# A change to a kernel

A Trainium2 kernel in Tile. Each change is traced through the code before it is run; then its result is given, and at the end why.

## The inputs

From the reference program:

~~~python
D_MODEL = 1024
BATCH = 1
SEQ = 256
DEPTH = 2
CTX_LEN = 256
GRID_W = 64
EPS = 1e-6
F32 = jnp.float32
HY_WIDTH = D_MODEL // 2
HY_ORDER = 2
HY_IN = (HY_ORDER + 1) * HY_WIDTH
HY_SHORT = 3
HY_BANDS = 16
HY_EMB = 2 * HY_BANDS + 1
HY_HIDDEN = 64
HY_DECAY_SLOW = -math.log(1e-2) / 1.5
HY_DECAY_FAST = -math.log(1e-2) / 0.3
HEAD_DIM = 64
N_Q_HEADS = (D_MODEL // 2) // HEAD_DIM
N_KV_HEADS = N_Q_HEADS // 4
Q_PER_KV = N_Q_HEADS // N_KV_HEADS
ATTN_WIDTH = N_Q_HEADS * HEAD_DIM
KV_WIDTH = N_KV_HEADS * HEAD_DIM
IN_EVEN = HY_IN + ATTN_WIDTH + 2 * KV_WIDTH
MIX_EVEN = HY_WIDTH + ATTN_WIDTH
ROPE_THETA = 10000.0
Q_BLOCK = 128
D_FF = 256 * ((8 * D_MODEL // 3 + 255) // 256)
S5_WIDTH = D_MODEL
S5_GROUP = 16
S5_GROUPS = S5_WIDTH // S5_GROUP
S5_STATE = 64
S5_DT_MIN = 1e-3
S5_DT_MAX = 1e-1
N_EXPERTS = 8
TOP_K = 2
D_FF_EXPERT = 7 * D_MODEL // 2
N_EVEN = (DEPTH + 1) // 2
N_ODD = DEPTH // 2
kernel_name = 'hybrid_hyena_gqa_s5_moe_dit'
~~~

The reference program's inputs, by name, type and shape:

~~~text
x: float32 [1, 256, 1024]
c: float32 [1, 1024]
ctx: float32 [1, 256, 1024]
c_ctx: float32 [1024]
ada_w: float32 [2, 1024, 6144]
ada_b: float32 [2, 6144]
norm_mix_pre: float32 [2, 1024]
norm_mix_post: float32 [2, 1024]
norm_ffn_pre: float32 [2, 1024]
norm_ffn_post: float32 [2, 1024]
ev_w_in: float32 [1, 1024, 2304]
ev_hy_conv_w: float32 [1, 3, 1536]
ev_hy_conv_b: float32 [1, 1536]
ev_hy_f_w1: float32 [1, 33, 64]
ev_hy_f_b1: float32 [1, 64]
ev_hy_f_w2: float32 [1, 64, 64]
ev_hy_f_b2: float32 [1, 64]
ev_hy_f_wout: float32 [1, 64, 2048]
ev_hy_freq: float32 [1, 64]
ev_hy_skip: float32 [1, 2, 512]
ev_q_norm: float32 [1, 64]
ev_k_norm: float32 [1, 64]
ev_w_out: float32 [1, 1024, 1024]
ev_ffn_w_gate: float32 [1, 1024, 2816]
ev_ffn_w_up: float32 [1, 1024, 2816]
ev_ffn_w_down: float32 [1, 2816, 1024]
od_w_in: float32 [1, 1024, 1024]
od_s5_lambda_re: float32 [1, 2, 64, 64]
od_s5_lambda_im: float32 [1, 2, 64, 64]
od_s5_log_step: float32 [1, 2, 64]
od_s5_b_re: float32 [1, 2, 64, 64, 16]
od_s5_b_im: float32 [1, 2, 64, 64, 16]
od_s5_c_re: float32 [1, 2, 64, 16, 64]
od_s5_c_im: float32 [1, 2, 64, 16, 64]
od_s5_d: float32 [1, 1024]
od_glu_w_a: float32 [1, 1024, 1024]
od_glu_w_b: float32 [1, 1024, 1024]
od_router: float32 [1, 1024, 8]
od_moe_w_gate: float32 [1, 8, 1024, 3584]
od_moe_w_up: float32 [1, 8, 1024, 3584]
od_moe_w_down: float32 [1, 8, 3584, 1024]
~~~

## The kernel

This version passes the check below. Parts that the changes do not touch are left out, as marked.

~~~python
import math
from contextlib import ExitStack
import numpy as np
import concourse.bass as bass
import concourse.tile as tile
from concourse import mybir
F32 = mybir.dt.float32
F32R = mybir.dt.float32r
BF16 = mybir.dt.bfloat16
I32 = mybir.dt.int32
AF = mybir.ActivationFunctionType
OP = mybir.AluOpType
AX = mybir.AxisListType
PSUM = bass.MemoryType.PSUM
P = 128
D = 1024
KD = D // P
TOK = 512
# ... lines 19 to 21 left out
NE = 8
FFE = 3584
def build(tc, A, out, stages=("s0", "mix0", "ffn0", "mix1", "moe"), dbg=None):
    nc = tc.nc
    V, S, G, T, SY = nc.vector, nc.scalar, nc.gpsimd, nc.tensor, nc.sync
    dbg = dbg or {}
    es = ExitStack()
    def open_pool(st, name, bufs=1, space=None, side=None):
# ... lines 30 to 36 left out
    hp = open_pool(es, "hp")
# ... lines 38 to 41 left out
    W_ = {"first": []}
# ... lines 43 to 45 left out
        W_["ring"] = [lambda: W_["p"].tile([P, 2048], F32, tag="w", name="w", bufs=raw)] * raw
    open_w(es, "wp", 4, 4)
    apool = open_pool(es, "ada", side="right")
    def bank(name, tag="b", n=None):
        return W_["ps"].tile([P, 512], F32, tag=tag, name=name, bufs=n or W_["n"])
    def fbank(name):
        return psf.tile([P, 512], F32, tag="f", name=name, bufs=1)
# ... lines 53 to 69 left out
    ident = cpk[:, 0:128]
    ones = cpk[:, 128:256]
    tri = cpk[:, 256:384]
    iota = cpk[:, 384:512]
    rope = cpk[:, 512:640].rearrange("p (t f) -> p t f", t=2)
    psel = cpk[:, 640:648]
    cnd = hp.tile([32, P], F32, tag="hH", name="cnd")
# ... lines 77 to 80 left out
    for i, nm in enumerate(("ev_hy_freq", "ev_hy_f_b1", "ev_hy_f_b2")):
        S.dma_start(cnd[16 + i:17 + i, :].rearrange("o (h c) -> o h c", h=2),
                    A[nm].unsqueeze(1).to_broadcast([1, 2, 64]))
    rows = hp.tile([P, P], F32, tag="hL", name="rows")
# ... lines 85 to 100 left out
    def prow(r, n, src, w=P):
# ... lines 102 to 114 left out
    def more_raw(*tiles):
        ts = [lambda t=t: t for t in tiles]
        W_["ring"] += ts
        return ts
    def kload(w2d, k0, c0, n):
        nk = 2048 // n
        w = raw_tile()
        SY.dma_start(w.rearrange("p (k c) -> p k c", k=nk),
                     w2d[k0 * P:(k0 + nk) * P, c0:c0 + n].rearrange("(k p) c -> p k c", p=P))
        return w
    def eload(W, e, k0, c0, n):
        if isinstance(e, int):
            return kload(W[e], k0, c0, n)
        nk = 2048 // n
        w = raw_tile()
        SY.dma_start(w.rearrange("p (k c) -> p k c", k=nk),
                     W[bass.ds(e, 1), k0 * P:(k0 + nk) * P, c0:c0 + n].rearrange("o (k p) c -> p (o k) c", p=P))
        return w
# ... lines 133 to 142 left out
        def get(o, n):
            h, l = hl[o // 1024]
            o %= 1024
            return h[:, o:o + n], l[:, o:o + n]
        return get
    def mm3(b, aH, aL, bH, bL, start, stop):
        T.matmul(b, aH, bH, start=start, stop=False)
        T.matmul(b, aL, bH, start=False, stop=False)
        T.matmul(b, aH, bL, start=False, stop=stop)
    def sqrt_table(after):
        d = sm.tile([P, 1], F32, tag="sqt", name="sqt")
        S.activation(d, after, AF.Sqrt, scale=0.0, bias=epsc)
    def split_to(h, l, src, eng=None):
        S.activation(h, src, AF.Copy)
        (eng or V).tensor_tensor(l, src, h.bitcast(F32), op=OP.subtract)
# ... lines 158 to 161 left out
        S.activation(q, ss, AF.Sqrt, scale=inv_n, bias=epsc if bias is None else bias)
        V.tensor_scalar(v, ss, inv_n, EPS if bias is None else bias, OP.mult, OP.add)
        V.reciprocal(y, q)
        V.tensor_tensor(q, y, y, op=OP.mult)
# ... lines 166 to 174 left out
        cs = slice(p * 2 * D, (p + 1) * 2 * D)
# ... lines 176 to 193 left out
        V.tensor_tensor(rb, b, rb, op=OP.add)
# ... lines 195 to 209 left out
    def gate_rows(layer, chunk, tp, streams=(0, 1)):
# ... lines 211 to 220 left out
        return [pool.tile([P, KD, TOK], F32R, tag=t_, name=t_) for t_ in ("hH", "hL")]
    def prenorm(t, x_, xs, mod, h2, tp, perm=False):
        hH, hL = h2
# ... lines 224 to 226 left out
        S.activation(sq, x_, AF.Square, accum_out=ss)
# ... lines 228 to 230 left out
        Gc, sh = mod()
# ... lines 232 to 256 left out
    def prenorm_all(mod, h2, tp, perm=False):
# ... lines 258 to 262 left out
    def boundary(t, x_, b2, rowg, mod, h2, tp, perm=False, store=None):
# ... lines 264 to 269 left out
    def token_major(hH, hL, W, c0, cb_=None, gets=None):
# ... lines 271 to 283 left out
    def xload(tp, ts=(0, 1, 2, 3)):
        xr = tp.tile([P, len(ts), D], F32, tag="xr", name="xr")
# ... lines 286 to 288 left out
    def xstore(xr, i, ts=(0, 1, 2, 3)):
# ... lines 290 to 292 left out
    def postnorm(x_, b2, rowg, tp, ss=None, tmt=None, out_=None, eng=None):
# ... lines 294 to 311 left out
    def sumsq(b, tp, tag="psq", n=1):
        ss = sm.tile([P, 1], F32, tag="qss", name="qss", bufs=4)
        sq = tp.tile([P, 512], BF16, tag=tag, name="psq", bufs=n)
        S.activation(sq, b, AF.Square, accum_out=ss)
        return ss
    NG = 64
# ... lines 318 to 332 left out
    def s5_prep():
        with tc.tile_pool(name="s5c", bufs=1) as pc_, ExitStack() as es5:
            PEt = pc_.tile([P, 3, NG, 8], F32, name="PEt")
            PFt = pc_.tile([P, 3, NG, 8], F32, name="PFt")
            co = pc_.tile([P, 2, NG], F32, name="co")
# ... lines 338 to 343 left out
                bb = pc_.tile([P, 2, 8, 16], F32, tag="bb", name="bb", bufs=2)
# ... lines 345 to 439 left out
            pb_ = es5.enter_context(tc.tile_pool(name="s5b", bufs=1))
# ... lines 441 to 495 left out
                    ks = pb_.tile([P, P], F32, tag="ks", name="ks")
# ... lines 497 to 535 left out
            hids[i] = hp.tile([P, 8, TOK], F32, tag=("hH", "hL")[i], name="hid")
# ... lines 537 to 543 left out
        V.tensor_tensor(hid(f), b, sg, op=OP.mult)
    def ffn_first(h2, tp, tag):
        hH, hL = h2
        banks = [[bank("gu", tag, 4) for f in range(2)] for W in range(2)]
        get = [wsplit(kload(W, 0, 0, 256)) for W in (Fg, Fu)]
# ... lines 549 to 607 left out
                h = fp.tile([P, 256], F32, tag="sh%d" % j, name="sh")
# ... lines 609 to 807 left out
            yH = hp.tile([P, KD, TOK], F32R, tag="hH", name="yH")
            yL = hp.tile([P, KD, TOK], F32R, tag="hL", name="yL")
# ... lines 810 to 903 left out
        hq = open_pool(esQ, "hq", side="right")
        op_ = open_pool(esD, "wo")
        open_ps(esD, "psD", 2)
        xr = xload(op_)
# ... lines 908 to 936 left out
    if "ffn0" in stages:
# ... lines 938 to 941 left out
        if "mix0" not in stages:
# ... lines 943 to 948 left out
            hq = open_pool(esQ, "hq", side="right")
# ... lines 950 to 952 left out
        gu = open_pool(es2, "gu")
# ... lines 954 to 960 left out
        for f2 in range(1, NFT // 2):
            sgs = []
            for W in (Fg, Fu):
                get = wsplit(kload(W, 0, f2 * 256, 256))
# ... lines 965 to 985 left out
        for p in range(2):
            xr = xload(dp, (2 * p, 2 * p + 1))
            bs = [[bank("dn", "dn", 4) for _ in range(2)] for t in range(2)]
            for f2 in range(NFT // 2):
                get = wsplit(kload(Fd, 2 * f2, 0, 1024))
# ... lines 991 to 1016 left out
        if "mix1" in stages:
            od0 = [wsplit(kload(A["od_w_in"][0], 4 * u, 0, 512), eng=G) for u in range(2)]
        n = 0
        while fill:
            step()
            n += 1
# ... lines 1023 to 1028 stand in the diff
        Gr, shr = mod_cols(1, 3, gffn1)
        Rm = cp.tile([P, KD, 32], F32, name="Rm")
        G.memset(Rm, 0.0)
        V.tensor_tensor(Rm[:, :, 0:NE], rt, Gr[:, :, 1:2].to_broadcast([P, KD, NE]), op=OP.mult)
        shB = tp.tile([P, KD, P], F32, tag="ct1", name="shB")
        V.tensor_copy(shB, shr[:, :, 1:2].to_broadcast([P, KD, P]))
        b = fbank("cr")
        for k in range(KD):
            T.matmul(b[:, 0:NE], shB[:, k, :], rt[:, k, :], start=(k == 0), stop=(k == KD - 1))
        crow = cp.tile([P, NE], F32, name="crow")
        V.tensor_copy(crow, b[:, 0:NE])
        R_.update(Rm=Rm, crow=crow, G=Gr[:, :, 1:2], sh=shr[:, :, 1:2])
    def route_setup(mp, tp, hf):
        hfS = hp.tile([P, 2, 2, D], F32R, tag="hH", name="hfS")
        R_.update(tp=tp, hf=hf, hfH=hfS[:, 0], hfL=hfS[:, 1])
# ... lines 1044 to 1049 stand in the diff
        tp, lg, rk, sel, posm = [R_[n] for n in ("tp", "lg", "rk", "sel", "posm")]
        xT = tp.tile([P, KD, P], F32, tag="xT", name="xT", bufs=2)
        for k4 in range(2):
            b = bank("xT", "y", 2)
            for k in range(4):
                T.transpose(b[:, k * P:(k + 1) * P], x_[:, (k4 * 4 + k) * P:(k4 * 4 + k + 1) * P], ident)
            o, i_ = xT[:, k4 * 4:k4 * 4 + 4, :], b.rearrange("p (k t) -> p k t", k=4)
# ... lines 1057 to 1062 left out
        S.activation(sq, x_, AF.Square, accum_out=ss)
        r = rsqrt_(ss, 1, 1.0 / D, "prs")
        b = bank("lg", "y", 2)
        for kk in range(2):
# ... lines 1067 to 1074 left out
        c1 = tp.tile([P, NE, NE], F32, tag="c1", name="c1", bufs=2)
        c2 = tp.tile([P, NE, NE], F32, tag="c2", name="c2", bufs=2)
        lo = lg[:, t, :].unsqueeze(1).to_broadcast(sh3)
        le = lg[:, t, :].unsqueeze(2).to_broadcast(sh3)
        V.tensor_tensor(c2, lo, le, op=OP.is_equal)
        V.tensor_tensor(c1, lo, le, op=OP.is_gt)
        V.tensor_tensor(c2, c2, R_["tie"], op=OP.mult)
        V.tensor_tensor(c1, c1, c2, op=OP.add)
        V.tensor_reduce(rk[:, t, :], c1, axis=AX.X, op=OP.add)
        V.tensor_scalar(sel[:, t, :], rk[:, t, :], 1.5, None, OP.is_lt)
        b = bank("pos", "y", 2)
        T.matmul(b[:, 0:NE], tri, sel[:, t, :], start=True, stop=(t == 0))
# ... lines 1087 to 1113 stand in the diff
            V.tensor_tensor(tq, lg, m[i], op=OP.mult)
            V.tensor_reduce(v[i], tq, axis=AX.X, op=OP.add)
        V.tensor_tensor(v[1], v[1], v[0], op=OP.subtract)
# ... lines 1117 to 1119 left out
        V.tensor_tensor(v[1], v[1], v[0], op=OP.mult)
        for i in range(2):
            V.tensor_tensor(m[i], m[i], v[i].to_broadcast([P, 2, NE]), op=OP.mult)
        V.tensor_tensor(R_["gate"], m[0], m[1], op=OP.add)
        b = fbank("cnt")
        for t in range(2):
# ... lines 1126 to 1142 stand in the diff
        one = tp.tile([P, n, n], F32, name="oone")
        V.scalar_tensor_tensor(one, rank.unsqueeze(1).to_broadcast(sh), 1.0,
                               iota[:, 0:n].unsqueeze(2).to_broadcast(sh), OP.add, OP.is_equal)
        def by_place(dst, src):
            q = scr("L")
            V.tensor_tensor(q, one, src.unsqueeze(1).to_broadcast(sh), op=OP.mult)
# ... lines 1149 to 1174 stand in the diff
            V.tensor_scalar(dst, src, g, sh, OP.mult, OP.add)
        else:
            S.activation(dst, src, AF.Identity, scale=g, bias=sh)
    def hd_tile():
        hds[0] ^= 1
        return apool.tile([P, 512], F32, tag=("adb", "adg")[hds[0]], name="hd")
    def moe_space():
        x1 = hp.tile([P, 2, 2048], F32, tag="hL", name="x1w")
        more_raw(x1[:, 0], x1[:, 1])
    def moe_first(sp, w0=()):
        r = W_["ring"]
        z = hq.tile([P, 2, 2048], F32, tag="hH", name="zw")
# ... lines 1187 to 1193 stand in the diff
        return split
    first, hds = {}, [0]
    esZ, es3, es6 = ExitStack(), ExitStack(), ExitStack()
    if "mix1" in stages:
        if "ffn0" not in stages:
            open_ps(es6, "psT", 4)
            fill.append(ada_pair(1, 0))
# ... lines 1201 to 1204 left out
            hq = open_pool(esQ, "hq", side="right")
# ... lines 1206 to 1210 left out
        mp = open_pool(es3, "m1")
        ax = mp.tile([P, 5, 2, NG, 2], F32, name="axl")
        some = more_raw(mp.tile([P, 2048], F32, name="rw"))
        S.dma_start(ax.rearrange("p l w g r -> p l w (g r)"), dA)
        U = []
        for h in range(2):
            U.append(mp.tile([P, 32 * 64 + 64], F32, tag="U%d" % h, name="U"))
            G.memset(U[h][:, 32 * 64:], 0.0)
        XS, St = {}, {}
        HG = NG // 2
# ... lines 1221 to 1225 left out
        def s5_in(h, cb_=None):
# ... lines 1227 to 1230 left out
            for q in range(4):
                b = bank("ut")
                for w in range(4):
                    gp = q * 4 + w
# ... lines 1235 to 1263 left out
        def s5_scan(h):
            gs = slice(h * HG, (h + 1) * HG)
# ... lines 1266 to 1346 left out
        GLU = ("od_glu_w_b", "od_glu_w_a")
# ... lines 1348 to 1358 left out
        XS[0] = hp.tile([P, 2, 32, HG, 2], F32, tag="hH", name="X0")
# ... lines 1360 to 1364 left out
        hw = hp.tile([P, 2, 2048], F32, tag="hL", name="hw")
        W_["first"] = [lambda: hw[:, 0], lambda: hw[:, 1]]
        s5_in(1, step)
        XS[1] = hp.tile([P, 2, 32, HG, 2], F32, tag="hL", name="X1")
        zS = hq.tile([P, 2, KD, 256], F32R, tag="hH", name="zS")
        sp = hq.tile([P, 2, 2048], F32, tag="hL", name="sp")
# ... lines 1371 to 1373 left out
        xw = hp.tile([P, 2, 2048], F32, tag="hH", name="xw")
# ... lines 1375 to 1408 left out
        moep = open_pool(esZ, "moe")
        xr = xload(moep, (2, 3))
# ... lines 1411 to 1434 left out
        get = [wsplit(kload(A[GLU[ab]][0], 4, 512, 512)) for ab in range(2)]
# ... lines 1436 to 1452 left out
    def overflow_expert(ei, rnd, op_, hq, m2, dP, hfH, hfL, acc, Wg, Wu, Wd, NC):
        pg = op_.tile([P, 4], F32, tag="pg", name="pg")
        SY.dma_start(pg, dP[rnd][bass.ds(ei, 1)].rearrange("o p c -> p (o c)"))
        s2 = m2.tile([P, 512], F32R, tag="mdH", name="s2", bufs=1)
        for t in range(2):
            V.tensor_scalar(s2[:, t * P:(t + 1) * P], iota, pg[:, t:t + 1], None, OP.is_equal)
        b = fbank("os")
        for t in range(2):
# ... lines 1461 to 1467 stand in the diff
                T.matmul(b[:, 0:P], src[:, t, k * P:(k + 1) * P], s2[:, t * P:(t + 1) * P],
                         start=(i == 0), stop=(i == 3))
            modulate(xg[:, k, 0:P], b[:, 0:P], k, True)
        def wdyn(W, k0, c0, n):
            nk = 2048 // n
            w = raw_tile()
            SY.dma_start(w.rearrange("p (k c) -> p k c", k=nk),
                         W[bass.ds(ei, 1), k0 * P:(k0 + nk) * P, c0:c0 + n].rearrange("o (k p) c -> p (o k) c", p=P))
            return w
        yb = [bank("oy", "yb") for _ in range(2)]
        for c in range(NC):
# ... lines 1479 to 1495 left out
            for u in range(2):
                w = wdyn(Wd, c * 4 + 2 * u, 0, 1024)
                for f2 in range(2):
                    f = 2 * u + f2
                    for h in range(2):
                        cs = slice(f2 * 1024 + h * 512, f2 * 1024 + (h + 1) * 512)
                        T.matmul(yb[h], hT[:, f * P:(f + 1) * P], w[:, cs], start=(c == 0 and f == 0),
                                 stop=(c == NC - 1 and f == 3))
        y = hq.tile([P, D], F32, tag="hL", name="oy")
        for h in range(2):
            V.tensor_copy(y[:, h * 512:(h + 1) * 512], yb[h])
        for t in range(2):
            for h in range(2):
                b = fbank("osc")
                cs = slice(h * 512, (h + 1) * 512)
                T.matmul(b, s2T[:, t * P:(t + 1) * P], y[:, cs], start=True, stop=True)
                V.scalar_tensor_tensor(acc[:, t, cs], b, pg[:, 2 + t:3 + t], acc[:, t, cs], OP.mult, OP.add)
    if "moe" in stages:
        es4 = ExitStack()
        if "mix1" not in stages:
# ... lines 1516 to 1520 left out
            moep = open_pool(esZ, "moe")
            xr = xload(moep, (2, 3))
            hq = open_pool(esQ, "hq", side="right")
            moe_space()
            sp = hq.tile([P, 2, 2048], F32, tag="hL", name="sp")
# ... lines 1526 to 1533 left out
        Wg, Wu, Wd = A["od_moe_w_gate"][0], A["od_moe_w_up"][0], A["od_moe_w_down"][0]
        mp = moep
        hfH, hfL, gate, posm, cnt = [R_[n] for n in ("hfH", "hfL", "gate", "posm", "cnt")]
        es3.close()
        es6.close()
        esA.close()
# ... lines 1540 to 1663 stand in the diff
                    b = bank("mht", "mt", 1)
                    for f in range(4):
                        T.transpose(b[:, f * P:(f + 1) * P], hd[:, f * P:(f + 1) * P], ident)
                    split_to(dH[:, j * 512:(j + 1) * 512], dL[:, j * 512:(j + 1) * 512], b)
                return dH, dL
            def down_big(s, c, dH, dL, yb):
                o, w = piece(c)
# ... lines 1671 to 1756 stand in the diff
            V.tensor_tensor(mxo, cnt[0:1, :], R_["cap"][0:1, :], op=OP.subtract)
            V.tensor_reduce(mxc, mxo, axis=AX.X, op=OP.max)
            V.tensor_scalar(mxc, mxc, 0.0, None, OP.max)
            V.tensor_copy(mxi, mxc)
            rv = nc.values_load(mxi[0:1, 0:1], min_val=0, max_val=2 * P)
            dP = [tc.dram_tile([NE, P, 4], F32, name="dP%d" % r) for r in range(2)]
            with tc.tile_pool(name="ovf", bufs=1) as op_:
                with tc.If(rv > 0):
                    for r in range(2):
                        pk = hq.tile([P, NE, 4], F32, tag="hL", name="pk")
                        V.tensor_tensor(pk[:, :, 0:2], posm.rearrange("p t e -> p e t"),
                                        R_["cap"].unsqueeze(2).to_broadcast([P, NE, 2]), op=OP.subtract)
                        if r:
# ... lines 1770 to 1780 stand in the diff
                postnorm(xr[:, t, :], [acc[:, t, 0:512], acc[:, t, 512:1024]], gfr, m2, None, tmt,
                         out[0, t * P:(t + 1) * P, :], G if t else V)
# ... lines 1783 to 1787 left out
def consts():
    L = 256
    f32 = np.float32
    pk = np.zeros((P, 648), f32)
# ... lines 1792 to 1803 left out
    tie = np.tile((e[None, :] < e[:, None]).astype(f32).reshape(1, 64), (P, 1))
# ... lines 1805 to 1809 left out
    fw = np.zeros((256, 512))
# ... lines 1811 to 1832 left out
_INS = ['x', 'c', 'ctx', 'c_ctx', 'ada_w', 'ada_b', 'norm_mix_pre', 'norm_mix_post', 'norm_ffn_pre',
# ... lines 1834 to 1839 left out
def kernel(**inputs):
# ... lines 1841 to 1844 left out
    src = {name: inputs[name] for name in _INS}
# ... lines 1846 to 1851 left out
    for i, (shape, dtype) in enumerate(_OUTS):
        dt = mybir.dt.from_np(np.dtype(dtype))
        outs.append(nc.dram_tensor(f"out_{i}_dram", shape, dt, kind="ExternalOutput").ap())
# ... lines 1855 to 1859 left out
~~~

## The check

Each version is built for the chip and then run in the instruction-level simulator with its race detector on. The run must end, and the outputs must be finite and agree with the reference within bounds. A version can fail by a data race, a semaphore race, a deadlock, NaN or inf, wrong values, a read of memory that it has not written, or a refusal by the build. The simulator fills memory that was never written with NaN and refuses most reads of bytes that still belong to an earlier tile. Tile gives a tile its slot at its first write; tiles of one tag take their slots in the order in which the code first writes them, while other ready work may be reordered; a deadlock over slots is found when the kernel is built.

## Change 1, to the kernel above

~~~diff
--- before.py
+++ after.py
@@ -1023,6 +1023,7 @@
             step(1, fill2)
         esE.close()
     R_, rr = {}, {}
+    ST = 1
     def route_operands(tp):
         rt = tp.tile([P, KD, NE], F32, name="rt")
         S.dma_start(rt, A["od_router"][0].rearrange("(k p) e -> p k e", p=P))
@@ -1044,6 +1045,7 @@
         for nm in ("lg", "rk", "sel", "gate", "posm"):
             R_[nm] = mp.tile([P, 2, NE], F32, name=nm)
         R_["cnt"] = mp.tile([P, NE], F32, name="cnt")
+        R_["rr"] = mp.tile([P, 2], F32, name="rr")
         R_["tie"] = mp.tile([P, NE, NE], F32, name="tie")
         S.dma_start(R_["tie"].rearrange("p a b -> p (a b)"), A["k_tie"])
     def route_tile(t, x_):
@@ -1087,27 +1089,27 @@
         if t:
             T.matmul(b[:, 0:NE], ones, sel[:, 0, :], start=False, stop=True)
         V.scalar_tensor_tensor(posm[:, t, :], b[:, 0:NE], 1.0, sel[:, t, :], OP.add, OP.mult)
-        rr[t] = r
+        rr[t] = R_["rr"][:, t:t + 1]
+        V.tensor_copy(rr[t], r)
     def route_rows(t, x_):
         for h in range(2):
             cs = slice(h * 512, (h + 1) * 512)
             hf = R_["hf"][:, t, cs]
             S.activation(hf, x_[:, cs], AF.Copy, scale=rr[t])
             split_to(R_["hfH"][:, t, cs], R_["hfL"][:, t, cs], hf, G)
-    def route_slots(tp, e2):
-        Sel = tp.tile([P, 2, 2, P], F32R, tag="Sel", name="Sel", bufs=1)
+    def place(t, s):
+        return R_["posm"][:, t, ST:ST + 1] if s == 0 else R_["posS"][:, t, s - 1:s]
+    def route_slots(tp, groups, n):
+        Sel = tp.tile([P, 2, n], F32R, tag="Sel", name="Sel", bufs=1)
         for t in range(2):
-            for e in range(2):
-                V.tensor_scalar(Sel[:, t, e, :], iota, place(t, e2 * 2 + e), None, OP.is_equal)
+            for s, p0, c0, w in groups:
+                V.tensor_scalar(Sel[:, t, c0:c0 + w], iota[:, p0:p0 + w], place(t, s), None, OP.is_equal)
         return Sel
-    def place(t, s):
-        return R_["posm"][:, t, s:s + 1] if s < 2 else R_["posS"][:, t, s - 2:s - 1]
-    def gate_of(t, s):
-        return R_["gate"][:, t, s:s + 1] if s < 2 else R_["gateS"][:, t, s - 2:s - 1]
     def route_gates(tp, m2):
         lg, rk, sel = R_["lg"], R_["rk"], R_["sel"]
         m = [tp.tile([P, 2, NE], F32, name="m%d" % i) for i in range(2)]
-        v = [m2.tile([P, 2, 1], F32, name="v%d" % i, bufs=1) for i in range(2)]
+        v2 = m2.tile([P, 2, 2, 1], F32, name="v2", bufs=1)
+        v = [v2[:, i] for i in range(2)]
         tq = tp.tile([P, 2, NE], F32, name="tq")
         for i in range(2):
             V.tensor_scalar(m[i], rk, float(i), None, OP.is_equal)
@@ -1126,17 +1128,24 @@
             T.matmul(b[:, 0:NE], ones, sel[:, t, :], start=(t == 0), stop=(t == 1))
         V.tensor_copy(R_["cnt"], b[:, 0:NE])
     def route_order(tp, room):
-        n = NE - 2
-        cnt, posm, gate = R_["cnt"], R_["posm"], R_["gate"]
+        n = NE - 1
+        m = n - ST
         sh = [P, n, n]
+        oth = {}
+        for nm in ("cnt", "posm", "gate"):
+            src = R_[nm] if nm != "cnt" else R_[nm].unsqueeze(1)
+            d = oth[nm] = tp.tile([P, src.shape[1], n], F32, name="o" + nm)
+            V.tensor_copy(d[:, :, 0:m], src[:, :, ST + 1:])
+            V.tensor_copy(d[:, :, m:], src[:, :, 0:ST])
+        cnt = oth["cnt"][:, 0]
         def scr(nm):
-            return room[:, 64 * "HL".index(nm):][:, 0:n * n].rearrange("p (a b) -> p a b", a=n)
+            return room["HL".index(nm)][:, 0:n * n].rearrange("p (a b) -> p a b", a=n)
         a, q = scr("H"), scr("L")
-        co = cnt[:, 2:].unsqueeze(1).to_broadcast(sh)
-        ce = cnt[:, 2:].unsqueeze(2).to_broadcast(sh)
+        co = cnt.unsqueeze(1).to_broadcast(sh)
+        ce = cnt.unsqueeze(2).to_broadcast(sh)
         V.tensor_tensor(q, co, ce, op=OP.is_equal)
         V.tensor_tensor(a, co, ce, op=OP.is_gt)
-        V.tensor_tensor(q, q, R_["tie"][:, 2:, 2:], op=OP.mult)
+        V.tensor_tensor(q, q, R_["tie"][:, 0:n, 0:n], op=OP.mult)
         V.tensor_tensor(a, a, q, op=OP.add)
         rank = tp.tile([P, n], F32, name="orank")
         V.tensor_reduce(rank, a, axis=AX.X, op=OP.add)
@@ -1149,26 +1158,40 @@
             V.tensor_reduce(dst, q, axis=AX.X, op=OP.add)
         R_["posS"] = tp.tile([P, 2, n], F32, name="posS")
         R_["gateS"] = tp.tile([P, 2, n], F32, name="gateS")
+        who = tp.tile([P, n], F32, name="owho")
+        G.memset(who, 0.0)
+        for e in range(1, ST):
+            G.memset(who[:, m + e:m + e + 1], float(e))
+        V.tensor_copy(who[:, 0:m], iota[:, ST:ST + m])
         num = tp.tile([P, n], F32, name="onum")
         numi = tp.tile([P, n], I32, name="onumi")
-        by_place(num, iota[:, 1:1 + n])
+        by_place(num, who)
         V.tensor_copy(numi, num)
         for t in range(2):
-            by_place(R_["posS"][:, t, :], posm[:, t, 2:])
-            by_place(R_["gateS"][:, t, :], gate[:, t, 2:])
+            by_place(R_["posS"][:, t, :], oth["posm"][:, t, :])
+            by_place(R_["gateS"][:, t, :], oth["gate"][:, t, :])
         cap = R_["cap"] = tp.tile([P, NE], F32, name="ocap")
-        G.memset(cap[:, 0:2], float(P))
-        V.tensor_scalar(cap[:, 2:], rank, float(n - 2) - 0.5, -64.0, OP.is_gt, OP.mult)
-        V.tensor_scalar(cap[:, 2:], cap[:, 2:], float(P), None, OP.add)
+        c1 = scr("H")[:, 0]
+        c2 = scr("L")[:, 0]
+        V.tensor_scalar(c1, rank, 1.5, -32.0, OP.is_gt, OP.mult)
+        V.tensor_scalar(c2, rank, 3.5, -32.0, OP.is_gt, OP.mult)
+        V.scalar_tensor_tensor(c1, c1, float(P), c2, OP.add, OP.add)
+        G.memset(cap, float(P))
+        V.tensor_copy(cap[:, ST + 1:], c1[:, 0:m])
+        V.tensor_copy(cap[:, 0:ST], c1[:, m:])
         return [nc.values_load(numi[0:1, i:i + 1], engines=[mybir.EngineType.SP], min_val=0, max_val=NE - 1)
                 for i in range(n)]
-    def route_scatter(SelT, Sel):
+    def route_scatter(m2, Sel, n, name, bufs=1):
         b = fbank("selT")
-        for e in range(2):
+        out = []
+        for i in range(n):
             for t in range(2):
-                o = e * 256 + t * P
-                T.transpose(b[:, o:o + P], Sel[:, t, e, :].bitcast(F32), ident)
-        S.activation(SelT, b.rearrange("p (e t) -> p e t", e=2), AF.Copy)
+                T.transpose(b[:, i * 256 + t * P:i * 256 + (t + 1) * P], Sel[:, t, i * P:(i + 1) * P].bitcast(F32), ident)
+        for i in range(n):
+            d = m2.tile([P, 256], F32R, tag="SelT" + name + str(i), name="SelT" + name, bufs=bufs)
+            S.activation(d, b[:, i * 256:(i + 1) * 256], AF.Copy)
+            out.append(d)
+        return out
     def modulate(dst, src, k, vec):
         g, sh = R_["G"][:, k, :], R_["sh"][:, k, :]
         if vec:
@@ -1187,7 +1210,7 @@
         once = [moep.tile([P, 2048], F32, tag=tag, name="yw") for tag in ("y", "acc")]
         W_["first"] = [lambda t=t: t for t in w0] + r + [lambda t=t: t for t in (*once, sp[:, 0], z[:, 0], z[:, 1], sp[:, 1])]
         r += [lambda: z[:, 0], lambda: z[:, 1]]
-        ws = [kload(A["od_moe_w_gate"][0, 0], 2 * u, 0, 1024) for u in range(2)]
+        ws = [kload(A["od_moe_w_gate"][0, ST], 2 * u, 0, 1024) for u in range(2)]
         def split():
             for u in range(2):
                 first[0, 0, 0, u] = wsplit(ws[u], eng=G)
@@ -1461,7 +1484,7 @@
             T.transpose(b[:, t * P:(t + 1) * P], s2[:, t * P:(t + 1) * P].bitcast(F32), ident)
         s2T = moep.tile([P, 512], F32, tag="Sel", name="s2T", bufs=1)
         V.tensor_copy(s2T[:, 0:256], b[:, 0:256])
-        xg = m2.tile([P, KD, 256], F32, tag="xgL", name="xg2", bufs=1)
+        xg = m2.tile([P, KD, P], F32, tag="xgL", name="xg2", bufs=1)
         for k in range(KD):
             b = fbank("og")
             for i, (src, t) in enumerate(((hfH, 0), (hfH, 1), (hfL, 0), (hfL, 1))):
@@ -1540,124 +1563,143 @@
         open_ps(es4, "psX", 2)
         if True:
             m2 = open_pool(es4, "moe2", 2)
-            def gather(e2):
-                if e2 % 2:
-                    xB = hq.tile([P, 2, KD, 256], F32R, tag="hL", name="xB")
-                    xH, xL = xB[:, 0], xB[:, 1]
+            NP = 4
+            SETS = {"T": ((3, 4, 5), (((2, 5, 0, 0, 64), (1, 4, 0, 64, 64)),
+                                      ((0, 3, 0, 0, 64), (0, 3, 64, 64, 32), (1, 4, 64, 96, 32)))),
+                    "P": ((6, 7), (((0, 6, 0, 0, 64), (1, 7, 0, 64, 64)),))}
+            num, gs_, xs_, SelT = [ST], {}, {}, {}
+            gts = m2.tile([P, 4], F32, name="gts", bufs=1)
+            def dispatch(Sel, n, put):
+                nb = 512 // n
+                for k0 in range(0, KD, nb):
+                    b = fbank("xg")
+                    for k in range(nb):
+                        kc = (k0 + k) * P
+                        for i, (src, t) in enumerate(((hfH, 0), (hfH, 1), (hfL, 0), (hfL, 1))):
+                            T.matmul(b[:, k * n:(k + 1) * n], src[:, t, kc:kc + P], Sel[:, t, :],
+                                     start=(i == 0), stop=(i == 3))
+                    put(k0, nb, b)
+            def gather(s, at=None):
+                if at is None:
+                    xH = m2.tile([P, KD, P], F32R, tag="xgH", name="xgH", bufs=1)
+                    xL = m2.tile([P, KD, P], F32R, tag="xgL", name="xgL", bufs=1)
                 else:
-                    xH = m2.tile([P, KD, 256], F32R, tag="xgH", name="xgH", bufs=1)
-                    xL = m2.tile([P, KD, 256], F32R, tag="xgL", name="xgL", bufs=1)
-                Sel = route_slots(mp, e2)
-                for k2 in range(KD // 2):
-                    b = bank("xg", "yb") if e2 == 0 and k2 % 2 else fbank("xg")
+                    xH, xL = at
+                Sel = route_slots(mp, ((s, 0, 0, P),), P)
+                def put(k0, nb, b):
                     u = hd_tile()
-                    for k in range(2):
-                        kc = (k2 * 2 + k) * P
-                        cs = slice(k * 256, (k + 1) * 256)
-                        for i, (src, t) in enumerate(((hfH, 0), (hfH, 1), (hfL, 0), (hfL, 1))):
-                            T.matmul(b[:, cs], src[:, t, kc:kc + P], Sel[:, t].rearrange("p e s -> p (e s)"),
-                                     start=(i == 0), stop=(i == 3))
-                    for k in range(2):
-                        cs = slice(k * 256, (k + 1) * 256)
-                        modulate(u[:, cs], b[:, cs], k2 * 2 + k, k)
-                    ks = slice(k2 * 2, k2 * 2 + 2)
-                    u = u.rearrange("p (k s) -> p k s", k=2)
-                    S.activation(xH[:, ks, :], u, AF.Copy)
-                    V.tensor_tensor(xL[:, ks, :], u, xH[:, ks, :].bitcast(F32), op=OP.subtract)
-                SelT[e2] = m2.tile([P, 2, 256], F32R, tag="SelT", name="SelT", bufs=2)
-                route_scatter(SelT[e2], Sel)
-                return xH, xL
-            def gather_pair():
-                Sel = mp.tile([P, 2, P], F32R, tag="Sel", name="SelP", bufs=1)
-                for t in range(2):
-                    for i in range(2):
-                        V.tensor_scalar(Sel[:, t, 64 * i:64 * i + 64], iota[:, 0:64], place(t, PAIR + i), None,
-                                        OP.is_equal)
-                xP = m2.tile([P, KD, P], F32, name="xP", bufs=1)
-                for k4 in range(2):
-                    b = fbank("xp")
-                    for k in range(4):
-                        kc = (k4 * 4 + k) * P
-                        for i, (src, t) in enumerate(((hfH, 0), (hfH, 1), (hfL, 0), (hfL, 1))):
-                            T.matmul(b[:, k * P:(k + 1) * P], src[:, t, kc:kc + P], Sel[:, t, :],
-                                     start=(i == 0), stop=(i == 3))
-                    for k in range(4):
-                        modulate(xP[:, k4 * 4 + k, :], b[:, k * P:(k + 1) * P], k4 * 4 + k, k % 2)
-                b = fbank("selP")
-                for t in range(2):
-                    T.transpose(b[:, t * P:(t + 1) * P], Sel[:, t, :].bitcast(F32), ident)
-                for t in range(2):
-                    T.matmul(b[:, 256:258], Sel[:, t, :].bitcast(F32),
-                             R_["gateS"][:, t, PAIR - 2:PAIR], start=(t == 0), stop=(t == 1))
-                SelT[PAIR] = m2.tile([P, 256], F32R, name="SelTP", bufs=1)
-                S.activation(SelT[PAIR], b[:, 0:256], AF.Copy)
-                gp = m2.tile([P, 1], F32, name="gp", bufs=1)
-                V.tensor_copy(gp[0:64], b[0:64, 256:257])
-                V.tensor_copy(gp[64:128], b[64:128, 257:258])
-                return xP, gp
-            NP = 4
+                    for k in range(nb):
+                        modulate(u[:, k * P:(k + 1) * P], b[:, k * P:(k + 1) * P], k0 + k, k % 2)
+                    u = u.rearrange("p (k s) -> p k s", k=nb)
+                    S.activation(xH[:, k0:k0 + nb, :], u, AF.Copy)
+                    V.tensor_tensor(xL[:, k0:k0 + nb, :], u, xH[:, k0:k0 + nb, :].bitcast(F32), op=OP.subtract)
+                dispatch(Sel, P, put)
+                SelT[s], = route_scatter(m2, Sel, 1, "b", 2)
+                xs_[s] = xH, xL
+            def gather_set(w):
+                tiles = SETS[w][1]
+                n = len(tiles)
+                Sel = route_slots(mp, [(s, p0, i * P + c0, m) for i, g in enumerate(tiles) for _, s, p0, c0, m in g],
+                                  n * P)
+                x = m2.tile([P, KD, n * P], F32, name="x" + w, bufs=1)
+                def put(k0, nb, b):
+                    for k in range(nb):
+                        modulate(x[:, k0 + k, :], b[:, k * n * P:(k + 1) * n * P], k0 + k, k % 2)
+                dispatch(Sel, n * P, put)
+                b = fbank("gS")
+                for i in range(n):
+                    for t in range(2):
+                        T.matmul(b[:, i * 8:i * 8 + NE - 1], Sel[:, t, i * P:(i + 1) * P].bitcast(F32),
+                                 R_["gateS"][:, t, :], start=(t == 0), stop=(t == 1))
+                gs = []
+                for i, g in enumerate(tiles):
+                    gt = gts[:, 0:1] if w == "P" else gts[:, 2 + i:3 + i]
+                    for _, s, _, c0, m in g:
+                        V.tensor_copy(gt[c0:c0 + m], b[c0:c0 + m, i * 8 + s - 1:i * 8 + s])
+                    gs.append(gt)
+                gs_[w] = gs
+                SelT[w] = route_scatter(m2, Sel, n, w)
+                xs_[w] = x
             def piece(c):
                 return c * 1024, min(1024, FFE - c * 1024)
-            def up_big(s, c, xH, xL, so, mid):
+            def units(c, n=1):
+                return n * piece(c)[1] // 256
+            def up_big(s, c, mid):
                 o, w = piece(c)
                 nh, nk = w // 512, 2048 // w
                 hds_ = []
                 for i, W in enumerate((Wg, Wu)):
                     bb = [bank("mgu", "gu", 4) for _ in range(nh)]
+                    xH, xL = xs_[s]
                     for u in range(KD // nk):
                         get = first.pop((s, c, i, u), None) or wsplit(eload(W, num[s], nk * u, o, w))
                         for h in range(nh):
                             for kk in range(nk):
                                 k = nk * u + kk
-                                mm3(bb[h], xH[:, k, so:so + P], xL[:, k, so:so + P],
-                                    *get(kk * w + h * 512, 512), k == 0, k == KD - 1)
+                                mm3(bb[h], xH[:, k, :], xL[:, k, :], *get(kk * w + h * 512, 512), k == 0, k == KD - 1)
                     for h in range(nh):
                         if i == 0:
                             hds_.append(hd_tile())
                             S.activation(hds_[h], bb[h], AF.Silu)
                         else:
                             V.tensor_tensor(hds_[h], bb[h], hds_[h], op=OP.mult)
-                    if i == 0:
-                        mid()
+                    mid(units(c))
                 return hds_
-            def pair_up(q, W):
-                b = bank("pgu", "gu", 4)
-                for u in range(2):
-                    ws = [eload(W, num[PAIR + i], 4 * u, q * 512, 512) for i in range(2)]
-                    for kk in range(4):
-                        k = 4 * u + kk
-                        for i in range(2):
-                            r = slice(64 * i, 64 * i + 64)
-                            T.matmul(b[r], xP[:, k, r], ws[i][:, kk * 512:(kk + 1) * 512],
-                                     start=(k == 0), stop=(k == KD - 1))
-                return b
-            def pair_gate(q):
-                S.activation(hdP, pair_up(q, Wg), AF.Silu)
-            def pair_hidden(q):
-                V.tensor_tensor(hdP, pair_up(q, Wu), hdP, op=OP.mult)
-                late.append(pair_turn)
-            def pair_turn():
-                b = bank("pht", "mt", 1)
-                for f in range(4):
-                    T.transpose(b[:, f * P:(f + 1) * P], hdP[:, f * P:(f + 1) * P], ident)
-                S.activation(hTP, b, AF.Copy)
-            def pair_down(q):
-                bb = [bank("py", "gu", 4) for _ in range(2)]
-                for u in range(2):
-                    ws = [eload(Wd, num[PAIR + i], q * 4 + 2 * u, 0, 1024) for i in range(2)]
+            def set_up(w, c, W):
+                o, wd = piece(c)
+                nh, nk = wd // 512, 2048 // wd
+                es_, tiles = SETS[w]
+                bb = [bank("sgu", "gu", 4) for _ in range(len(tiles) * nh)]
+                for u in range(KD // nk):
+                    ws = [eload(W, num[e], nk * u, o, wd) for e in es_]
+                    for kk in range(nk):
+                        k = nk * u + kk
+                        for h in range(nh):
+                            for i, g in enumerate(tiles):
+                                for wi, _, _, c0, m in g:
+                                    T.matmul(bb[i * nh + h][c0:c0 + m], xs_[w][:, k, i * P + c0:i * P + c0 + m],
+                                             ws[wi][:, kk * wd + h * 512:kk * wd + h * 512 + 512],
+                                             start=(k == 0), stop=(k == KD - 1))
+                return bb
+            def set_gate(w, c):
+                for j, b in enumerate(set_up(w, c, Wg)):
+                    S.activation(hdS[j], b, AF.Silu)
+            def set_hidden(w, c):
+                bb = set_up(w, c, Wu)
+                for j, b in enumerate(bb):
+                    V.tensor_tensor(hdS[j], b, hdS[j], op=OP.mult)
+                for j in range(len(bb)):
+                    b = bank("sht", "mt", 1)
+                    for f in range(4):
+                        T.transpose(b[:, f * P:(f + 1) * P], hdS[j][:, f * P:(f + 1) * P], ident)
+                    S.activation(hdS[j], b, AF.Copy)
+            def set_down(w, c):
+                o, wd = piece(c)
+                nh = wd // 512
+                es_, tiles = SETS[w]
+                n = len(tiles)
+                bb = [bank("sy", "gu", 4) for _ in range(n * 2)]
+                for u in range(wd // 256):
+                    ws = [eload(Wd, num[e], o // P + 2 * u, 0, 1024) for e in es_]
                     for f2 in range(2):
                         f = 2 * u + f2
                         for h in range(2):
-                            for i in range(2):
-                                T.matmul(bb[h][64 * i:64 * i + 64], hTP[:, f * P + 64 * i:f * P + 64 * i + 64],
-                                         ws[i][:, f2 * 1024 + h * 512:f2 * 1024 + (h + 1) * 512],
-                                         start=(f == 0), stop=(f == 3))
+                            for i, g in enumerate(tiles):
+                                for wi, _, _, c0, m in g:
+                                    a = (f % 4) * P + c0
+                                    T.matmul(bb[h * n + i][c0:c0 + m], hdS[i * nh + f // 4][:, a:a + m],
+                                             ws[wi][:, f2 * 1024 + h * 512:f2 * 1024 + (h + 1) * 512],
+                                             start=(f == 0), stop=(f == wd // P - 1))
                 for h in range(2):
-                    cs = slice(h * 512, (h + 1) * 512)
-                    if q:
-                        V.tensor_tensor(yP[:, cs], bb[h], yP[:, cs], op=OP.add)
-                    else:
-                        S.activation(yP[:, cs], bb[h], AF.Copy)
+                    for i in range(n):
+                        y = yS[:, i, h * 512:(h + 1) * 512]
+                        if c:
+                            V.tensor_tensor(y, bb[h * n + i], y, op=OP.add)
+                        else:
+                            S.activation(y, bb[h * n + i], AF.Copy)
+                if c == NP - 1:
+                    for i in range(n):
+                        done.append((w, i))
             def turn(hds_):
                 dH, dL = [m2.tile([P, 1024], F32R, tag="md" + n, name="md" + n, bufs=1) for n in "HL"]
                 for j, hd in enumerate(hds_):
@@ -1671,86 +1713,93 @@
                 for u in range(w // 256):
                     get = wsplit(eload(Wd, num[s], o // P + 2 * u, 0, 1024))
                     order = [(f2, h) for f2 in range(2) for h in range(2)]
-                    if u == w // 256 - 1 and s == PAIR - 1 and c == NP - 1:
+                    if u == w // 256 - 1 and s == 2 and c == NP - 1:
                         order.sort(key=lambda o: o[1])
                     for f2, h in order:
                         f = 2 * u + f2
                         fs = slice(f * P, (f + 1) * P)
                         mm3(yb[h], dH[:, fs], dL[:, fs], *get(f2 * 1024 + h * 512, 512),
                             c == 0 and f == 0, c == NP - 1 and f == w // P - 1)
-            def scatter(acc, s, yH, yL):
+            def finish(w, i):
+                yH, yL = xy[:, 0, 0:D], xy[:, 0, D:2 * D]
+                for h in range(2):
+                    cs = slice(h * 512, (h + 1) * 512)
+                    if w in SETS:
+                        src, g = yS[:, i, cs], gs_[w][i]
+                        S.activation(yH[:, cs], src, AF.Copy, scale=g)
+                        V.scalar_tensor_tensor(yL[:, cs], src, g, yH[:, cs].bitcast(F32), OP.mult, OP.subtract)
+                    else:
+                        split_to(yH[:, cs], yL[:, cs], i[h])
+                return w, i, yH, yL
+            def scatter(w, i, yH, yL, last=False):
                 for t in range(2):
-                    sT = SelT[PAIR][:, t * P:(t + 1) * P] if s == PAIR else SelT[s // 2][:, s % 2, t * P:(t + 1) * P]
+                    sT = (SelT[w][i] if w in SETS else SelT[w])[:, t * P:(t + 1) * P]
                     for h in range(2):
-                        b = bank("sct", "gu", 4) if t and s == PAIR - 1 else fbank("sct")
+                        b = bank("sct", "gu", 4) if t and last else fbank("sct")
                         cs = slice(h * 512, (h + 1) * 512)
                         T.matmul(b, sT, yH[:, cs], start=True, stop=False)
                         T.matmul(b, sT, yL[:, cs], start=False, stop=True)
-                        if s == PAIR:
+                        if w in SETS:
                             V.tensor_tensor(acc[:, t, cs], b, acc[:, t, cs], op=OP.add)
                         else:
-                            V.scalar_tensor_tensor(acc[:, t, cs], b, gate_of(t, s), acc[:, t, cs], OP.mult, OP.add)
-            def finish(s, yb):
-                y = mp.tile([P, 2, D], F32R, tag="y", name="ym")
-                yH, yL = y[:, 0], y[:, 1]
-                for h in range(2):
-                    cs = slice(h * 512, (h + 1) * 512)
-                    if s == PAIR:
-                        S.activation(yH[:, cs], yb[:, cs], AF.Copy, scale=gp)
-                        V.scalar_tensor_tensor(yL[:, cs], yb[:, cs], gp, yH[:, cs].bitcast(F32), OP.mult, OP.subtract)
-                    else:
-                        split_to(yH[:, cs], yL[:, cs], yb[h])
-                return s, yH, yL
-            PAIR = NE - 2
-            num = [0, 1]
-            xs_, SelT, ybs = {}, {}, {}
-            xs_[0] = gather(0)
+                            g = R_["gate"][:, t, ST:ST + 1] if w == 0 else R_["gateS"][:, t, w - 1:w]
+                            V.scalar_tensor_tensor(acc[:, t, cs], b, g, acc[:, t, cs], OP.mult, OP.add)
+            tasks = [(s, c) for s in range(3) for c in range(NP)] + [None]
+            steps = [(f, w, c) for w in "TP" for c in range(NP) for f in (set_gate, set_hidden, set_down)]
+            done, ybs = [], {}
+            all_b, all_s, seen = 3 * 42, 5 * 42, {"big": 0, "small": 0}
+            def mid(n):
+                seen["big"] += n
+                for d in done:
+                    scatter(*finish(*d))
+                done.clear()
+                while steps and i and seen["small"] * (all_b - 18) <= (seen["big"] - 10) * all_s:
+                    f, w, c = steps.pop(0)
+                    f(w, c)
+                    seen["small"] += units(c, len(SETS[w][0]))
+            i = 0
+            gather(0)
             dump("lg", R_["lg"])
-            tasks = [(s, c) for s in range(PAIR) for c in range(NP)] + [None]
-            steps = [(f, q) for q in range(FFE // 512) for f in (pair_gate, pair_hidden, pair_down)]
-            pend, done, late = None, [], []
-            def mid():
-                if i > 1 and steps:
-                    f, q = steps.pop(0)
-                    f(q)
+            pend = None
             for i, task in enumerate(tasks):
                 hd_ = None
                 if task is not None:
                     s, c = task
                     if c == 0:
                         ybs[s] = [bank("yb", "yb") for _ in range(2)]
-                    hd_ = up_big(s, c, *xs_[s // 2], (s % 2) * P, mid)
-                    if late:
-                        late.pop()()
-                    if steps == []:
-                        steps = None
-                        done.append(finish(PAIR, yP))
-                for d in done:
-                    scatter(acc, *d)
-                done = []
+                    hd_ = up_big(s, c, mid)
                 if pend is not None:
                     (s1, c1), d1 = pend
                     down_big(s1, c1, *d1, ybs[s1])
                     if c1 == NP - 1:
-                        done.append(finish(s1, ybs.pop(s1)))
+                        done.append((s1, ybs.pop(s1)))
+                    if task is not None:
+                        mid(units(c1))
                 pend = (task, turn(hd_)) if task is not None else None
                 if i == 0:
                     route_gates(mp, m2)
                     dump("gate", gate)
-                    hdP = m2.tile([P, 512], F32, name="hdP", bufs=1)
-                    num += route_order(mp, hdP)
-                    xP, gp = gather_pair()
-                    yP = m2.tile([P, D], F32, name="yP", bufs=1)
-                    hTP = m2.tile([P, 512], F32, name="hTP", bufs=1)
+                    hdS = [m2.tile([P, 512], F32, name="hdS%d" % j, bufs=1) for j in range(4)]
+                    num += route_order(mp, hdS)
+                    gather_set("T")
                 if i == 1:
                     acc = mp.tile([P, 2, D], F32, tag="acc", name="acc")
                     G.memset(acc, 0.0)
-                if task in ((1, 1), (3, 1)):
-                    xs_[task[0] // 2 + 1] = gather(task[0] // 2 + 1)
-                if task == (PAIR - 1, NP - 1):
+                    xy = hq.tile([P, 2, 2048], F32R, tag="hL", name="xy")
+                    yS = mp.tile([P, 2, D], F32, tag="y", name="yS")
+                    gather(1, [xy[:, 1, h * 1024:(h + 1) * 1024].rearrange("p (k s) -> p k s", k=KD) for h in range(2)])
+                if i == 2:
+                    gather_set("P")
+                if task == (1, 0):
+                    gather(2)
+                    fw = hp.tile([P, 2, 2048], F32, tag="hH", name="fw")
+                    late = more_raw(fw[:, 0], fw[:, 1])
+                if task == (2, NP - 1):
                     gfr = m2.tile([P, D], F32, tag="xgH", name="gfr", bufs=1)
                     S.dma_start(gfr, adr[1, 1:2, 5 * D:6 * D].to_broadcast([P, D]))
-            done, = done
+            assert not steps and len(done) == 1
+            done = finish(*done[0])
+            W_["ring"] = [w for w in W_["ring"] if w not in late]
             mxo = mp.tile([1, NE], F32, name="mxo")
             mxc = mp.tile([1, 1], F32, name="mxc")
             mxi = mp.tile([1, 1], I32, name="mxi")
@@ -1770,11 +1819,19 @@
                             V.tensor_scalar(pk[:, :, 0:2], pk[:, :, 0:2], float(-P), None, OP.add)
                         V.tensor_copy(pk[:, :, 2:4], gate.rearrange("p t e -> p e t"))
                         SY.dma_start(dP[r].rearrange("e p c -> p e c"), pk)
+                    hfS = hp.tile([P, 2, 2, D], F32R, tag="hH", name="hfO")
+                    hfH, hfL = hfS[:, 0], hfS[:, 1]
+                    for t in range(2):
+                        for h in range(2):
+                            cs = slice(h * 512, (h + 1) * 512)
+                            u = hd_tile()
+                            S.activation(u, xr[:, t, cs], AF.Copy, scale=rr[t])
+                            split_to(hfH[:, t, cs], hfL[:, t, cs], u)
                     for r in range(2):
                         with tc.For_i(0, NE, 1) as ei:
                             overflow_expert(ei, r, op_, hq, m2, dP, hfH, hfL, acc, Wg, Wu, Wd, FFE // 512)
-            sqrt_table(done[2][:, D - 1:D].bitcast(F32))
-            scatter(acc, *done)
+            sqrt_table(done[3][:, D - 1:D].bitcast(F32))
+            scatter(*done, last=True)
             ptags = ["mdL", "mdH"]
             for t in range(2):
                 tmt = (lambda: m2.tile([P, 512], F32, tag=ptags.pop(), name="ptm", bufs=1)) if t else hd_tile
~~~

### Trace

1. Hunks in order.
- `ST = 1` names the expert served first.
- `R_["rr"]` [P,2] keeps the row scales; `rr[t]` becomes a view of it.
- `place`, `route_slots(tp, groups, n)`: Sel is now [P,2,n], tag "Sel".
- `route_gates`: `v2` replaces two tiles.
- `route_order`: n=7 others, m=6, permuted copies, scratch in `room[0]`, `room[1]`, new caps, `who`.
- `route_scatter`: tags SelTb0 (bufs 2), SelTT0, SelTT1, SelTP0.
- `moe_first` preloads expert `ST`.
- `xg2` shrinks to [P,KD,P], tag xgL.
- Main body: `SETS`, `dispatch`, `gather`, `gather_set`, `set_*`, `finish`, `scatter`, `mid`; `xy` on hq tag "hL", `yS` on tag "y", `fw` on hp tag "hH".
- Overflow: `hfO` rebuilt on hp tag "hH"; the tail is `scatter(*done, last=True)`.

2. Do slots and capacities agree? `who[:, 0:m]` copies `iota[:, 1:7]`. The old code used `iota[:, 1:1+n]` for experts 2 to 7, so this gives 2..7, and `who[:, 6]` is the memset 0. The `oth` copies use the same order: columns 2..7, then 0. `c1` is 128, less 32 for rank>1.5, less 32 for rank>3.5. Ranks 0,1 get 128, ranks 2,3 get 96, ranks 4,5,6 get 64. Slot s is rank s-1. In "T", slot 3 takes 64+32, slot 4 takes 64+32, slot 5 takes 64; in "P", slots 6 and 7 take 64 each. They match, and `cap[:, ST+1:]` with `cap[:, 0:ST]` undoes the permutation.

3. Are the partial-partition matmuls sound? `bb[...][c0:c0+m]` starts at 0, 64 or 96 with 64 or 32 rows. The Trainium skill's PSUM page limits a `first_mm` clear on trn2 to the bank and the 32-partition quadrants written. Tile 1 of "T" writes quadrants 0-1, 2 and 3, so its three open groups do not clear one another. The skill's TensorE page admits starts 0/32/64/96. The gate matmuls in `gS` run one group to its end before the next, at separate columns, so cleared bits there lose no data.

4. Do PSUM banks run out? Tags: yb 2, gu 4, mt 1 and the f bank 1, which is 8. `set_up` for T at c=0 makes 2*2=4 banks on "gu". `mid` runs after `up_big` has drained its own `bb`, and `set_hidden` drains before its transposes. This fits.

5. Does the step pacing end with `assert not steps and len(done) == 1`? all_b=126, all_s=210.
- At i=0, `while steps and i` is false; big reaches 8.
- At i=1, big=12: 0 <= 420, so `set_gate` for T runs and small=12. At big=16, 1296 <= 1260 is false. At big=20 after `down_big`, 1296 <= 2100, so `set_hidden` runs.
- At the end, the last P step has small=206 before it, and 206*108=22248. At i=10's last `mid`, big=116 and 106*210=22260, so the step runs there. The set's `done` entry is scattered by the next `mid`, at big=118.
- At i=12 the task is None, so no `mid` follows, and `done` holds only `(2, yb)`. The assertion holds.

6. Is `hfS` dropped too soon? `fw` takes hp "hH" at task (1,0), after gather 0, T, 1, P and 2 have all been written in the code. Later readers get `hfO`, rebuilt from `xr` and `rr[t]`. `late` is filtered out of the ring before that, so no load touches `fw` once `hfO` owns the slot. The body of `raw_tile` is left out.

7. Does SelTb0 with two buffers serve three gathers? At i=4, `down_big(0,3)` appends `(0, yb)` and `mid` scatters it, reading SelT[0]; only then does `gather(2)` run. Tag xgH is last read by `up_big(0,3)` at i=3. Both close. `SelT[w][i]` for a set is a list entry, and for an integer w the whole tile is used, so the lookups agree.

8. Who owns hq tag "hL"? Take `xy` through its life. At i=1: `xy = hq.tile([P, 2, 2048], F32R, tag="hL", name="xy")`. The earlier holder is `sp`, whose halves stand at the end of `W_["first"]`. Raw loads before the i=1 block number 8 at i=0 and 8+12+4+12 at i=1, 44 in all. The length of `w0` and of the ring is left out, so only plausibility can be claimed here.

9. Does anything take that slot while `xy` is still wanted? `finish` sets `yH, yL = xy[:, 0, 0:D], xy[:, 0, D:2 * D]`. After the loop, `done = finish(*done[0])` writes them for the third big expert. Next, inside `with tc.If(rv > 0):`, the unchanged line `pk = hq.tile([P, NE, 4], F32, tag="hL", name="pk")` asks for the same tag, followed by `y = hq.tile([P, D], F32, tag="hL", name="oy")` in `overflow_expert`. After the If stand `sqrt_table(done[3][:, D - 1:D]...)` and `scatter(*done, last=True)`, whose matmuls `T.matmul(b, sT, yH[:, cs], ...)` read `xy`. In the old code the late result lay in `mp` tag "y", and hq "hL" held only `xB`, whose readers had ended.

10. Is there a second buffer? `hq = open_pool(esQ, "hq", side="right")` takes the default `bufs=1`, and neither tile call passes `bufs`. So "hL" has one slot.

11. Can the late readers move ahead of the If? A tile's release waits on all its accessors, so `pk` cannot be written until the last scatter matmul has read `xy`. The t=0 scatter writes `fbank("sct")`, tag "f", one buffer, and tiles of one tag are first written in code order. The overflow body has `fbank("os")`, `fbank("og")` and `fbank("osc")` before it, all in the If. The If is scheduled as one unit. So the t=0 matmuls must follow the If, while the If's first write to `pk` must follow those matmuls. The t=1 banks use "gu", but that does not free `xy`. The wait is circular.

12. Does the data matter, as when no expert overflows? The If body is traced and scheduled whatever `rv` is, so the slot demand exists at build time.

13. Remaining places. `xg2` at [P,KD,P] fits its use `xg[:, k, 0:P]`. `gfr` on tag xgH follows the last up projection of s=2. `hfO` on hp "hH" follows `fw`'s last use and has no reader after the If. `hd_tile` in the overflow block is read at once by `split_to`. None shows another fault.

14. Weighing: routing, caps, banks and pacing agree. One circular wait stands: `pk` needs the single hq "hL" slot while `xy` is still to be read by the final scatter, which is held behind the If. It arises on every schedule and is met while slots are allocated. A less likely form would be a refused read of `xy` after its slot has passed on. The forecast is a deadlock found at build.

Verdict before the run: it deadlocks (chance of passing: 5 in 100).

### Result

The version deadlocked.

~~~text
DeadlockException: Deadlock detected!
Tile pk_14082 (needed by I-14081, BassTileConditionalBlock from kernel.py::1813) is waiting for a slot of tag 'hL' of pool 'hq' (bufs=1); all of that tag's slots are held by xy_9775.
If the tiles on a line above must be live at the same time, raise bufs= for their tag or give some of them another tag.
  line 1912, in kernel: with tile.TileContext(nc) as tc:
~~~

## Trying a fix

Steps 9 to 11 found it: pk_14082, needed by the conditional block, waits for the one slot of 'hL' in 'hq', held by xy_9775 for the final scatter. The last result needs another home; moep's tag "y" is free once yS is read, and keeps that scatter late.

~~~diff
--- before.py
+++ after.py
@@ -1721,6 +1721,6 @@
                         mm3(yb[h], dH[:, fs], dL[:, fs], *get(f2 * 1024 + h * 512, 512),
                             c == 0 and f == 0, c == NP - 1 and f == w // P - 1)
-            def finish(w, i):
-                yH, yL = xy[:, 0, 0:D], xy[:, 0, D:2 * D]
+            def finish(w, i, y2=None):
+                yH, yL = (xy[:, 0, 0:D], xy[:, 0, D:2 * D]) if y2 is None else (y2[:, 0], y2[:, 1])
                 for h in range(2):
                     cs = slice(h * 512, (h + 1) * 512)
@@ -1799,5 +1799,6 @@
                     S.dma_start(gfr, adr[1, 1:2, 5 * D:6 * D].to_broadcast([P, D]))
             assert not steps and len(done) == 1
-            done = finish(*done[0])
+            yl = mp.tile([P, 2, D], F32R, tag="y", name="yl")
+            done = finish(*done[0], y2=yl)
             W_["ring"] = [w for w in W_["ring"] if w not in late]
             mxo = mp.tile([1, NE], F32, name="mxo")
~~~

The last reader of xy becomes a scatter inside the loop, so the slot can be free before the block, and pk can take it. The new tile has the size of yS, whose readers end with the P set's finish, and the printed overflow lines do not ask for tag "y". No space is added. The rebuilt hfO on "hH" was never reached by the allocator and could hide a second fault, as could a numerical error; both look unlikely. Chance of passing: 84 in 100.

The patched version passed the check.

The run confirms that a separate tile for the last result removes the deadlock, with xy's last readers now inside the loop; the patched version was not run on a chip. The patch cures the fault for the check and keeps the late scatter. It gives up nothing of the change beyond `xy` as the home of that one result. Another place to mend would be the tag of `pk` and of `oy`, both together.

## Why change 1 failed

The deciding rule comes from the language: tiles of one tag share its `bufs` slots, and an If is scheduled as one unit. A tile requested inside the block therefore cannot wait for a reader that runs after it. What holds the t=0 part of the final scatter behind the block is the single-buffer tag "f": its tiles are first written in code order, and the block's `fbank` tiles come first.

Before the change the same two overflow requests were harmless: the late result lay in `mp` tag "y", and `xB` on "hL" had no later readers.

On a chip. The build stops while the instructions are being ordered, so no program exists and nothing reaches a chip.

The trace in hindsight. The forecast was right, for the right cause: steps 9 to 11 give the slot, its single buffer and the circular wait.

Step 8 has two slips, neither deciding. "8 at i=0": two of those come from `first[0, 0, 0, u]`, loaded in `moe_first`, so at most six are loaded there; 44 counts those two. "whose halves stand at the end of `W_["first"]`": `sp[:, 0]` is fourth from last, before `z[:, 0], z[:, 1]`.

Step 5 recounts correctly: big 116 at i=10, 22248 against 22260.

Steps 6 and 8 rested on left-out lines (`raw_tile`, the ring's length). The pass of the patched version leaves no fault shown by the check there. Step 11's tag "f" order follows from the rule on tags in the check and the printed `fbank` lines; the message does not name it.

To carry over. When a result that is read after a conditional block moves to another pool tag, list every tile of that tag first written inside the block, helper functions included; if the tag has no slot to spare, as here with `bufs=1`, one such tile deadlocks the build when the late readers cannot run before the block.
